# A change to a kernel

A Trainium2 kernel in raw Bass. Each change is traced through the code before it is run; then its result is given, and at the end why.

## The inputs

From the reference program:

~~~python
D_MODEL = 1024
BATCH = 1
SEQ = 1024
DEPTH = 1
DEC_BATCH = 8
DEC_SEQ = 1
PAST_LEN = 8192
PAGE_SIZE = 128
MIX_WIDTH = D_MODEL
A_WIDTH = 3 * MIX_WIDTH // 8
A_HEADS = 4
A_HEAD_DIM = A_WIDTH // A_HEADS
CHUNK = 128
B_WIDTH = 3 * MIX_WIDTH // 8
B_BLOCKS = 8
B_BLOCK_DIM = B_WIDTH // B_BLOCKS
CONV_WIDTH = 4
LRU_C = 8.0
C_WIDTH = MIX_WIDTH - A_WIDTH - B_WIDTH
C_HEADS = 4
C_HEAD_DIM = C_WIDTH // C_HEADS
N_MEM = 256
IN_WIDTH = 3 * A_WIDTH + 2 * B_WIDTH + 2 * C_WIDTH
EPS = 1e-6
kernel_name = "hymba_gmlp_rglru_memxattn_step"
_drawn_inputs = setup_inputs
def setup_inputs(seed: int = 0) -> dict:
    key = jax.random.key(seed)
    ks = jax.random.split(key, 32)
    f32 = jnp.float32
    nrm = lambda k, s, sc: jax.random.normal(k, s, f32) * sc
    a_init = jax.random.uniform(ks[20], (DEPTH, B_WIDTH), f32, 0.9, 0.999)
    return {
        "x_prompt": nrm(ks[0], (BATCH, SEQ, D_MODEL), 1.0),
        "x_sample": nrm(ks[1], (DEC_BATCH, DEC_SEQ, D_MODEL), 1.0),
        "mem_prompt": nrm(ks[2], (BATCH, N_MEM, D_MODEL), 1.0),
        "cache_mem_k": nrm(ks[3], (DEPTH, DEC_BATCH, N_MEM, C_HEADS, C_HEAD_DIM), 1.0),
        "cache_mem_v": nrm(ks[4], (DEPTH, DEC_BATCH, N_MEM, C_HEADS, C_HEAD_DIM), 1.0),
        "state_conv": nrm(ks[5], (DEPTH, DEC_BATCH, CONV_WIDTH - 1, B_WIDTH), 1.0),
        "state_h": nrm(ks[6], (DEPTH, DEC_BATCH, B_WIDTH), 0.5),
        "g_pre": 1.0 + nrm(ks[7], (DEPTH, D_MODEL), 0.02),
        "g_post": 1.0 + nrm(ks[8], (DEPTH, D_MODEL), 0.02),
        "w_in": nrm(ks[9], (DEPTH, D_MODEL, IN_WIDTH), D_MODEL ** -0.5),
        "w_out": nrm(ks[10], (DEPTH, MIX_WIDTH, D_MODEL), MIX_WIDTH ** -0.5),
        "g_v": 1.0 + nrm(ks[11], (DEPTH, A_WIDTH), 0.02),
        "w_s": nrm(ks[12], (DEPTH, A_HEADS, CHUNK, CHUNK), CHUNK ** -0.5),
        "b_s": 1.0 + nrm(ks[13], (DEPTH, A_HEADS, CHUNK), 0.02),
        "w_conv": nrm(ks[14], (DEPTH, CONV_WIDTH, B_WIDTH), CONV_WIDTH ** -0.5),
        "b_conv": nrm(ks[15], (DEPTH, B_WIDTH), 0.01),
        "w_a": nrm(ks[16], (DEPTH, B_BLOCKS, B_BLOCK_DIM, B_BLOCK_DIM), B_BLOCK_DIM ** -0.5),
        "b_a": nrm(ks[17], (DEPTH, B_WIDTH), 0.01),
        "w_x": nrm(ks[18], (DEPTH, B_BLOCKS, B_BLOCK_DIM, B_BLOCK_DIM), B_BLOCK_DIM ** -0.5),
        "b_x": nrm(ks[19], (DEPTH, B_WIDTH), 0.01),
        "lru_lambda": jnp.log(a_init) - jnp.log1p(-a_init),
        "g_mem": 1.0 + nrm(ks[21], (DEPTH, D_MODEL), 0.02),
        "w_mk": nrm(ks[22], (DEPTH, D_MODEL, C_WIDTH), D_MODEL ** -0.5),
        "w_mv": nrm(ks[23], (DEPTH, D_MODEL, C_WIDTH), D_MODEL ** -0.5),
    }
def setup_inputs(seed=0):
    import zlib
    import numpy as np
    out = dict(_drawn_inputs(seed))
    spreads = {}
    factors = {'g_post': 38.735,
     'g_v': 25.641,
     'b_s': 45.084,
     'b_a': 22.797,
     'b_x': 8.0,
     'g_mem': 20.508,
     'cache_mem_k': 3.904,
     'cache_mem_v': 3.118}
    for name, (base, spread) in spreads.items():
        noise = np.random.default_rng([zlib.crc32(name.encode()), seed]).standard_normal(out[name].shape)
        drawn = base * np.exp(spread * noise) if base else spread * noise
        out[name] = __import__('jax').numpy.asarray(drawn.astype(out[name].dtype))
    for name, factor in factors.items():
        out[name] = (out[name] * factor).astype(out[name].dtype)
    return out
~~~

## The kernel

This version passes the check below. Parts that the changes do not touch are left out, as marked.

~~~python
from contextlib import ExitStack
import numpy as np
import concourse.bass as bass
from concourse import mybir
F = mybir.dt.float32
R = mybir.dt.float32r
ALU = mybir.AluOpType
ACT = mybir.ActivationFunctionType
AX = mybir.AxisListType
P = 128
DM = 1024
NT, NS = 1024, 8
TT = NT + NS
KT = DM // P
NG = 3
GN = TT // NG
# ... lines 17 to 19 left out
NL = 32
EPS = 1e-6
NM, MT = 256, 2
NH, HD = 4, 64
AH, AD = 4, 96
AW = AH * AD
# ... lines 26 to 31 left out
                  ("lam", 3), ("st_conv", 72), ("st_h", 24), ("b_s", 4)):
    PAR[_name] = _at
    _at += _n
# ... lines 35 to 41 stand in the diff
    def mark(self, ins):
        ins.then_inc(self.sem, 1)
# ... lines 44 to 49 left out
def build(nc, d):
    with ExitStack() as ctx:
        def sb(name, shape, dt=F):
            return ctx.enter_context(nc.sbuf_tensor(name, shape, dt))
        def sem(name):
            return ctx.enter_context(nc.semaphore(name))
        x_hi, x_lo = sb("x_hi", [P, KT, TT], R), sb("x_lo", [P, KT, TT], R)
        w_stage = sb("w_stage", [P, 2, DM])
# ... lines 58 to 71 stand in the diff
        negm = sb("negm", [P, 4])
        sums, rsum = sb("sums", [P, 4]), sb("rsum", [P, 4])
        nsp, lt = sb("nsp", [P, 3]), sb("lt", [P, 6, 3])
        qb = sb("qb", [P, 2, NS, NH])
# ... lines 76 to 82 stand in the diff
             nc.sbuf_tensor("x_ring", [P, 2, TT], F) as x_ring, \
             nc.sbuf_tensor("probsT", [P, TT], F) as probsT:
            pass
        MIX0, Z0 = 0, KT * TT
        XR0 = Z0 + 11 * TT
        PT0 = XR0 + 2 * TT
        filled = 0
        def over(name, at, shape):
            nonlocal filled
            if at > filled:
                sb(f"gap_{name}", [P, at - filled])
# ... lines 94 to 107 stand in the diff
        w_mem = zf[:, 4 * TT:4 * TT + KT * 512].rearrange("p (k m) -> p k m", k=KT)
        mem_nat = zf[:, 8 * TT:8 * TT + MT * DM].rearrange("p (k m) -> p k m", k=MT)
# ... lines 110 to 116 stand in the diff
        y_out = zf[:, 5 * TT:5 * TT + 2 * DM].rearrange("p (c n) -> p c n", c=2)
        g_post = zf[:, 7 * TT:7 * TT + DM]
# ... lines 119 to 125 stand in the diff
        def wo_source(n):
            if n in (0, 1, 7):
# ... lines 128 to 131 left out
        par_in, rows_in, gatew_in, wsT_in, memn_in = map(sem, (
            "par_in", "rows_in", "gatew_in", "wsT_in", "memn_in"))
        memT_in = [sem(f"memT_in{i}") for i in range(4)]
        wm_in = [sem(f"wm_in{i}") for i in range(4)]
        xT_in = [sem(f"xT_in{k}") for k in range(KT)]
# ... lines 137 to 139 left out
        wo_in = [sem(f"wo_in{i}") for i in range(KT)]
        gpost_in = sem("gpost_in")
        y_stored = [sem(f"y_stored{i}") for i in range(2)]
        kv_stored, conv_stored, h_stored, vs_stored, ys_stored = map(sem, (
# ... lines 144 to 156 left out
            "sc_done", "negm_done", "p_done", "pTp_done", "pThi_done", "pTlo_done"))
        pv_done, attn_done, attnT_done, c_done = map(sem, ("pv_done", "attn_done", "attnT_done", "c_done"))
# ... lines 159 to 164 stand in the diff
         xs_in) = map(sem, (
            "oshi_done", "os_done", "ys_done", "yslo_done", "ysum_done", "yssq_done",
            "ysroot_done", "ys_ready", "xs_in"))
        vsq_done, vsum_done, vroot_done, vr_done, vn_done = map(sem, (
            "vsq_done", "vsum_done", "vroot_done", "vr_done", "vn_done"))
        gasig_done, ga_done, gar_done = map(sem, ("gasig_done", "ga_done", "gar_done"))
        sp_done, mix_done, mT_done, a_done = map(sem, ("sp_done", "mix_done", "mT_done", "a_done"))
        decay_done, rest_done, root_b_done, scan_done, placed = map(sem, (
            "decay_done", "rest_done", "root_b_done", "scan_done", "placed"))
# ... lines 174 to 184 left out
        def _(sp):
# ... lines 186 to 194 left out
            for k in range(KT):
# ... lines 196 to 199 left out
                sp.dma_start(mixT[:, k, :], d["xT"][:, k, :]).then_inc(xT_in[k], 16)
            sp.wait_ge(wlo_done, 1)
            load_w(2, 0)
            for i in range(4):
                kk = slice(2 * i, 2 * i + 2)
                sp.dma_start(memT[:, kk, :], d["memT"][:, kk, :]).then_inc(memT_in[i], 16)
                sp.dma_start(w_mem[:, kk, :], d["w_mem"][:, kk, :]).then_inc(wm_in[i], 16)
            sp.dma_start(mem_nat, d["mem_nat"]).then_inc(memn_in, 16)
            sp.wait_ge(wlo_done, 2)
# ... lines 209 to 215 stand in the diff
                    load_w(i * 2 + (4 + u), u)
            sp.wait_ge(kv_done, 2)
            sp.dma_start(d["o_kv"], kv[:, :, :]).then_inc(kv_stored, 16)
# ... lines 219 to 261 left out
            sp.dma_start(x_s, d["x_all"][TT - NL:TT, :]).then_inc(xs_in, 16)
# ... lines 263 to 273 left out
            sp.dma_start(d["o_y"][NT:TT, :], y_s[NL - NS:NL].rearrange("p a b -> p (a b)")).then_inc(ys_stored, 16)
# ... lines 275 to 283 left out
            sp.wait_ge(kv_stored, 16)
# ... lines 285 to 288 left out
        def _(pe):
# ... lines 290 to 325 left out
            pe.wait_ge(xsum_done, KT - 1)
# ... lines 327 to 355 left out
            with pe.Fori(0, 4) as i:
                for u in range(2):
# ... lines 358 to 374 left out
                    for h in range(NH):
                        if h % 2 == 0:
                            pe.wait_ge(pTlo_done, s * 2 + (h // 2 + 1))
                        for mt in range(MT):
                            pT = slice((2 * h + mt) * P, (2 * h + mt + 1) * P)
                            pe.matmul(ps[:, 7, h * 2 * HD:(h + 1) * 2 * HD], probsT_hi[:, pT], v_hl[:, mt, h, :],
                                      start=(mt == 0), stop=(mt == 1), skip_group_check=True)
                            last = pe.matmul(ps[:, 7, h * 2 * HD:h * 2 * HD + HD], probsT_lo[:, pT],
                                             v_hl[:, mt, h, 0:HD], start=False, stop=True,
                                             skip_group_check=True)
# ... lines 385 to 387 left out
                    for t in range(2):
                        last = pe.transpose(ps[:, 7, t * P:(t + 1) * P],
# ... lines 390 to 416 stand in the diff
                if c == 1:
                    pe.wait_ge(c_done, 8)
                if c >= 2:
                    pe.wait_ge(vt_used, c - 1)
                for j in range(3):
                    last = pe.transpose(ps[:, 6 + c % 2, j * P:(j + 1) * P],
                                        zT[:, 5 + j, col0(c):col0(c) + P], ident[:, :])
# ... lines 424 to 433 stand in the diff
                    for t in range(2):
                        last = pe.matmul(ps[:, 5, mt * 32 + n * NH:mt * 32 + (n + 1) * NH],
                                         cache_ring[:, n % 6, t * NM + mt * P:t * NM + (mt + 1) * P],
                                         qb[:, t, n, :], start=(t == 0), stop=(t == 1))
                last.then_inc(cache_read, 1)
            def sample_values(n):
                part = NS + n
                pe.wait_ge(c_in[part % 6], 16 * (part // 6 + 1))
                for t in range(2):
                    at = (t * NS + n) * NH
# ... lines 444 to 516 left out
            def product(u, k, n, x):
                ok, cols = slice(k * P, (k + 1) * P), slice(n * 512, (n + 1) * 512)
# ... lines 519 to 525 left out
            for x, k in enumerate(K_ORDER):
                for n in range(2):
                    cols = slice(n * 512, (n + 1) * 512)
# ... lines 529 to 544 left out
        def _(act):
            own = Tally(act, act_own)
            def split_w(m, slot, arrived):
# ... lines 548 to 550 left out
                act.activation(w_hi[:, slot, :], w_stage[:, slot, :], ACT.Copy).then_inc(whi_done, 1)
# ... lines 552 to 556 left out
            act.activation(w_hi[:, 0, 0:WF], w_stage[:, 0, 0:WF], ACT.Copy).then_inc(wfirsthi_done, 1)
            act.wait_ge(par_in, 16)
            for k in range(KT):
                if k == 1:
                    act.wait_ge(w_in[0], 16)
                    act.activation(w_hi[:, 0, WF:DM], w_stage[:, 0, WF:DM], ACT.Copy).then_inc(whi_done, 1)
# ... lines 563 to 565 left out
                act.activation(x_hi[:, k, :], mixT[:, k, :], ACT.Copy, scale=pc("g_pre", k)).then_inc(xhi_done, 1)
            for k in range(KT):
                act.wait_ge(xlo_done, k + 1)
                act.activation(mixT[:, k, :], mixT[:, k, :], ACT.Square).then_inc(xsq_done, 1)
# ... lines 570 to 574 left out
            act.wait_ge(xsum_done, KT - 1)
            for i in range(4):
                kk = slice(2 * i, 2 * i + 2)
                act.wait_ge(memg_done, i + 1)
                act.activation(memT_hi[:, kk, :], memT[:, kk, :], ACT.Copy).then_inc(mhi_done, 1)
                act.wait_ge(wm_in[i], 16)
                act.activation(w_mem_hi[:, kk, :], w_mem[:, kk, :], ACT.Copy).then_inc(mhi_done, 1)
# ... lines 582 to 592 left out
            for mt in range(MT):
                act.activation(kv[:, mt, :], ps[:, 3 + mt, :], ACT.Copy, scale=rstd[:, mt:mt + 1]).then_inc(kv_done, 1)
            act.wait_ge(kv_done, 2)
            act.activation(v_hl[:, :, :, 0:HD], kv[:, :, 256:512].rearrange("p m (h n) -> p m h n", h=NH),
                           ACT.Copy).then_inc(vhi_done, 1)
            def split_q(c0, slot):
                for hh in range(2):
                    r = slice(hh * HD, (hh + 1) * HD)
                    act.activation(q_st[r, slot, hh, :, :], zT[r, 0:2, bass.ds(c0, P)], ACT.Copy).then_inc(qhi_done, 1)
# ... lines 602 to 604 left out
            for src in range(2):
                for hh in range(2):
                    r, to = slice(hh * HD, (hh + 1) * HD), (hh + src) % 2
                    act.activation(k_hh[to * HD:(to + 1) * HD, hh, :, :],
                                   ps[r, 5, :].rearrange("p (t n) -> p t n", t=2), ACT.Copy,
                                   scale=-HD ** -0.5).then_inc(khi_done, 1)
            for j in range(2):
                act.wait_ge(z_used, 3 * (T_GC + j + 1))
                act.activation(sig_c[j], mixT[:, 6 + j, :], ACT.Sigmoid).then_inc(gcsig_done, 1)
            def attention(s):
# ... lines 615 to 622 left out
                for b in range(2):
                    act.wait_ge(pTp_done, s * 2 + (b + 1))
                    act.activation(probsT_hi[:, b * 512:(b + 1) * 512], ps[:, 5 + b, :],
                                   ACT.Copy).then_inc(pThi_done, 1)
# ... lines 627 to 631 left out
                    split_w(i * 2 + (ATT0 + 2 + v), v, i * 16 + 64)
                    attention(i * 2 + (v + 1))
# ... lines 634 to 639 stand in the diff
                    act.wait_ge(gate_done, n + 1)
                    act.activation(dst[:, g * GN:(g + 1) * GN], ps[:, 3 + n % 3, 0:GN], ACT.Sigmoid,
                                   bias=pc(bias, j)).then_inc(gate_used, 1)
            def decay(j):
                act.wait_ge(gate_used, 6 * (j + 1))
                act.wait_ge(placed, 2 * j)
                act.activation(s_th, s_r, ACT.Tanh, scale=nsp[:, j:j + 1]).then_inc(decay_done, 1)
                act.activation(s_a2, s_r, ACT.Exp, scale=lt[:, 5, j:j + 1]).then_inc(decay_done, 1)
                act.wait_ge(decay_done, 3 * j + 2)
# ... lines 649 to 655 stand in the diff
            def root_b(j):
                act.wait_ge(rest_done, j + 1)
# ... lines 658 to 660 left out
            for j in range(2):
                act.wait_ge(z_used, 3 * (T_GA + j + 1))
                act.activation(zT[:, 9 + j, :], mixT[:, j, :], ACT.Sigmoid).then_inc(gasig_done, 1)
            act.wait_ge(pTp_done, 16)
            act.wait_ge(qb_done, 4)
            act.wait_ge(conv_done, 3)
# ... lines 667 to 679 stand in the diff
            split_tile(14)
            act.wait_ge(vsum_done, 9)
            act.activation(rstdv[:, :], ssv[:, :], ACT.Sqrt, scale=1.0 / AD, bias=eps[:, :]).then_inc(vroot_done, 1)
# ... lines 683 to 688 stand in the diff
            split_tile(15)
            act.wait_ge(scan_done, 2)
            gate_sigmoids(1, 0)
            act.wait_ge(snegm_done, 1)
            act.wait_ge(kv_stored, 16)
            act.activation(p_s, ps[0:32, 5, 0:NM], ACT.Exp, bias=sst[:, 1:2], scale=HD ** -0.5,
                           accum_out=sst[:, 2:3]).then_inc(sp_exp, 1)
            gate_sigmoids(1, 1)
            gate_sigmoids(1, 2)
            place(0)
            split_tile(16)
            decay(1)
# ... lines 701 to 706 stand in the diff
                act.wait_ge(gbm_done, g)
                act.activation(s_sig, zT[:, 8 + g, :], ACT.Sigmoid).then_inc(gbsig_done, 1)
                act.wait_ge(scan_done, 4)
                gate_sigmoids(2, g)
# ... lines 711 to 715 left out
            def split_o(c0, slot):
                act.activation(o_hi[:, slot, :].rearrange("p (k n) -> p k n", k=KT),
                               mixT[:, :, bass.ds(c0, P)], ACT.Copy).then_inc(ohi_done, 1)
            def y_stats(c, u):
# ... lines 720 to 722 left out
                act.activation(probs[:, 0:DM].rearrange("p (a b) -> p a b", a=2), ps[:, 3 * u:3 * u + 2, :],
                               ACT.Square, accum_out=sy[:, u:u + 1]).then_inc(ysq_done, 1)
# ... lines 725 to 732 left out
            for n, k in enumerate(K_ORDER):
# ... lines 734 to 738 left out
                act.activation(wo_hi[:, k, 0:DM], wo_source(n), ACT.Copy).then_inc(wohi_done, 1)
# ... lines 740 to 742 left out
            act.activation(o_s[:, :, 0:NL], mixT[:, :, TT - NL:TT], ACT.Copy).then_inc(oshi_done, 1)
# ... lines 744 to 746 left out
            act.activation(probsT[0:NL, 0:DM].rearrange("p (a b) -> p a b", a=2), ps[NL:2 * NL, 6:8, :],
                           ACT.Copy).then_inc(yslo_done, 1)
            act.wait_ge(ysum_done, 1)
            act.wait_ge(ysq_done, 1)
            act.activation(probs[0:NL, 0:DM].rearrange("p (a b) -> p a b", a=2), y_s, ACT.Square,
                           accum_out=sy[0:NL, 2:3]).then_inc(yssq_done, 1)
            act.wait_ge(yssq_done, 1)
            act.activation(sy[0:NL, 3:4], sy[0:NL, 2:3], ACT.Sqrt, scale=1.0 / DM,
                           bias=eps[0:NL, :]).then_inc(ysroot_done, 1)
# ... lines 756 to 769 left out
        def _(pool):
            def low_w(m, slot):
                pool.wait_ge(whi_done, m + 1)
                pool.tensor_tensor(w_lo[:, slot, :], w_stage[:, slot, :], w_hi[:, slot, :].bitcast(F),
                                   ALU.subtract).then_inc(wlo_done, 1)
            pool.memset(ident[:, :], 0.0).then_inc(const_set, 1)
# ... lines 776 to 779 left out
            pool.memset(ones[:, :], 1.0).then_inc(const_set, 1)
# ... lines 781 to 783 left out
            for i in range(4):
                kk = slice(2 * i, 2 * i + 2)
                pool.wait_ge(mhi_done, 2 * i + 2)
                pool.tensor_tensor(w_mem_lo[:, kk, :], w_mem[:, kk, :], w_mem_hi[:, kk, :].bitcast(F),
                                   ALU.subtract).then_inc(wmlo_done, 1)
            low_w(3, 1)
            pool.wait_ge(wsT_in, 16)
            pool.affine_select(out=wsT[:, :, :], in_=wsT[:, :, :], compare_op=ALU.is_ge, fill=0.0, base=0,
                               pattern=[[0, AH], [1, P]], channel_multiplier=-1).then_inc(w_masked, 1)
            low_w(4, 0)
            pool.wait_ge(q_done, 2)
            with pool.Fori(0, 4) as i:
                for u in range(2):
# ... lines 797 to 799 left out
                    for hh in range(2):
                        r, to = slice(hh * HD, (hh + 1) * HD), slice((1 - hh) * HD, (2 - hh) * HD)
                        pool.tensor_tensor(q_st[to, u, hh, :, :], zT[r, 0:2, bass.ds(i * (2 * P) + u * P, P)],
                                           q_st[r, u, hh, :, :].bitcast(F), ALU.subtract).then_inc(qc_done, 1)
# ... lines 804 to 810 stand in the diff
                pool.tensor_tensor(mixT[:, j, :], mixT[:, j, :], rstdB[:, :], ALU.mult).then_inc(gar_done, 1)
            low_w(13, 1)
# ... lines 813 to 823 left out
            def low_o(c0, slot):
                pool.tensor_tensor(o_lo[:, slot, :].rearrange("p (k n) -> p k n", k=KT),
                                   mixT[:, :, bass.ds(c0, P)],
                                   o_hi[:, slot, :].bitcast(F).rearrange("p (k n) -> p k n", k=KT),
                                   ALU.subtract).then_inc(o_done, 1)
            def add_x(c, u, arrived):
                pool.wait_ge(y_used, c + 2)
                pool.wait_ge(x_in[u], arrived)
                pool.tensor_tensor(y_out[:, u, :], y_out[:, u, :], x_ring[:, u, 0:DM], ALU.add).then_inc(y_ready, 1)
# ... lines 833 to 835 left out
            pool.tensor_tensor(o_s[:, :, NL:2 * NL], mixT[:, :, TT - NL:TT], o_s[:, :, 0:NL].bitcast(F),
                               ALU.subtract).then_inc(os_done, 1)
# ... lines 838 to 846 left out
        def _(dve):
            own = Tally(dve, dve_own)
            def evac(m, g, dst):
                dve.wait_ge(z_done, m * 3 + (g + 1))
                dve.tensor_tensor(dst, ps[:, g, 0:GN], rstdB[:, g * GN:(g + 1) * GN], ALU.mult).then_inc(z_used, 1)
            def raw(m, g, dst):
                dve.wait_ge(z_done, m * 3 + (g + 1))
                dve.tensor_copy(dst, ps[:, 3 * m + g, 0:GN]).then_inc(z_used, 1)
# ... lines 855 to 863 left out
            low_w(0, slice(0, WF)).then_inc(wfirstlo_done, 1)
            for k in range(KT):
                if k in (1, 2):
                    dve.wait_ge(whi_done, k)
                    low_w(k - 1, slice(WF, DM) if k == 1 else slice(0, DM)).then_inc(wlo_done, 1)
                dve.wait_ge(xhi_done, k + 1)
                dve.scalar_tensor_tensor(x_lo[:, k, :], mixT[:, k, :], pc("g_pre", k), x_hi[:, k, :].bitcast(F),
                                         ALU.mult, ALU.subtract).then_inc(xlo_done, 1)
            for k in range(1, KT):
                dve.wait_ge(xsq_done, k + 1)
                dve.tensor_tensor(probs[:, :], mixT[:, 0, :] if k == 1 else probs[:, :], mixT[:, k, :],
                                  ALU.add).then_inc(xsum_done, 1)
# ... lines 876 to 881 left out
            for i in range(4):
                kk = slice(2 * i, 2 * i + 2)
                dve.wait_ge(memT_in[i], 16)
                dve.tensor_tensor(memT[:, kk, :], memT[:, kk, :],
                                  pc("g_mem", 2 * i, 2).unsqueeze(2).broadcast_to([P, 2, NM]), ALU.mult).then_inc(memg_done, 1)
                dve.wait_ge(mhi_done, 2 * i + 1)
                dve.tensor_tensor(memT_lo[:, kk, :], memT[:, kk, :], memT_hi[:, kk, :].bitcast(F),
                                  ALU.subtract).then_inc(mlo_done, 1)
# ... lines 890 to 902 left out
            for hh in range(2):
                r = slice(hh * HD, (hh + 1) * HD)
                for to in range(2):
                    dve.scalar_tensor_tensor(k_ll[to * HD:(to + 1) * HD, hh, :, :],
                                             ps[r, 5, :].rearrange("p (t n) -> p t n", t=2), -HD ** -0.5,
                                             k_hh[r, hh, :, :].bitcast(F), ALU.mult, ALU.subtract).then_inc(klo_done, 1)
# ... lines 909 to 919 left out
            def attend(m, s, c0, dst, between=(None,) * 3):
# ... lines 921 to 928 left out
                for b in range(2):
                    half = slice(b * 512, (b + 1) * 512)
                    dve.wait_ge(pThi_done, s * 2 + (b + 1))
                    dve.tensor_tensor(probsT_lo[:, half], ps[:, 5 + b, :], probsT_hi[:, half].bitcast(F),
                                      ALU.subtract).then_inc(pTlo_done, 1)
# ... lines 934 to 943 left out
                dve.tensor_tensor(by_head, by_head, rsum[:, :].unsqueeze(2).broadcast_to([P, NH, HD]), ALU.mult).then_inc(attn_done, 1)
# ... lines 945 to 948 left out
                cols = mixT[:, 6:8, bass.ds(c0, P)]
                dve.tensor_tensor(cols, ps[:, 7, 0:256].rearrange("p (t n) -> p t n", t=2), cols,
                                  ALU.mult).then_inc(c_done, 1)
            def convolve(j):
# ... lines 953 to 959 left out
                def first():
# ... lines 961 to 966 left out
                def third():
                    own.wait()
                    tap(3).then_inc(conv_done, 1)
# ... lines 970 to 980 left out
            def decay_rates():
                dve.wait_ge(elam_done, 1)
                own.link(dve.tensor_scalar(lt[:, 3, :], lt[:, 1, :], 2.0, None, ALU.add))
# ... lines 984 to 987 left out
                for n in range(15, 2, -2):
                    own.link(dve.scalar_tensor_tensor(lt[:, 5, :], lt[:, 5, :], 1.0 / n, lt[:, 4, :], ALU.add, ALU.mult))
                own.link(dve.scalar_tensor_tensor(lt[:, 5, :], lt[:, 5, :], 1.0, lt[:, 3, :], ALU.add, ALU.mult))
# ... lines 991 to 1006 stand in the diff
                dve.scalar_tensor_tensor(s_th, s_a2, 1.0, s_th, ALU.add, ALU.mult).then_inc(rest_done, 1)
            def scan(j):
# ... lines 1009 to 1011 left out
                dve.tensor_tensor_scan(s_th[:, 0:NT], s_r[:, 0:NT], s_i[:, 0:NT], 0.0, ALU.mult, ALU.add).then_inc(scan_done, 1)
                own.link(dve.tensor_tensor(s_th[:, NT:TT], s_r[:, NT:TT], pc("st_h", 8 * j, 8), ALU.mult))
                dve.tensor_tensor(s_th[:, NT:TT], s_th[:, NT:TT], s_i[:, NT:TT], ALU.add).then_inc(scan_done, 1)
# ... lines 1015 to 1023 left out
            for q, (c0, n) in enumerate(((0, 4), (4, 4), (8, 1))):
                vv = v_tok[:, c0:c0 + n, :].rearrange("p c (h n) -> p (c h) n", h=AH)
                dve.tensor_tensor(vv, vv, rstdv[:, 16 * q:16 * q + 4 * n].unsqueeze(2).broadcast_to([P, 4 * n, AD]),
                                  ALU.mult).then_inc(vr_done, 1)
            dve.wait_ge(rows_in, 16)
            for q, (c0, n) in enumerate(((0, 4), (4, 4), (8, 1))):
# ... lines 1030 to 1037 stand in the diff
            for g in range(NG):
                evac(14, g, zT[:, 9, grp(g)])
                if g == 0:
                    dve.wait_ge(s2_done, 1)
                    own.link(dve.tensor_reduce(sst[:, 0:1], ps[0:32, 5, 0:NM], AX.X, ALU.max))
                    dve.tensor_scalar(sst[:, 1:2], sst[:, 0:1], -HD ** -0.5, None, ALU.mult).then_inc(snegm_done, 1)
                if g == 2:
                    dve.wait_ge(sp_exp, 1)
                    own.link(dve.reciprocal(sst[:, 3:4], sst[:, 2:3]))
                    dve.tensor_scalar(p_s, p_s, sst[:, 3:4], None, ALU.mult).then_inc(sp_norm, 1)
                for c in range(3 * g, 3 * g + 3):
                    vc = v_tok[:, c, :].rearrange("p (h n) -> p h n", h=AH)
                    if c < NCH:
                        dve.wait_ge(sp_done, c + 1)
                        dve.tensor_tensor(vc, ps[:, 6 + c % 2, 0:AW].rearrange("p (h n) -> p h n", h=AH),
                                          pc("b_s", 0, 4).unsqueeze(2).broadcast_to([P, AH, AD]), ALU.add).then_inc(mix_done, 1)
                    else:
                        dve.wait_ge(vn_done, 3)
                        dve.wait_ge(vs_stored, 16)
                        own.link(dve.tensor_tensor(vc, vc, rows[:, AW:AW + 4].unsqueeze(2).broadcast_to([P, AH, AD]), ALU.mult))
# ... lines 1058 to 1063 stand in the diff
                    dve.wait_ge(mT_done, c + 1)
                    n, a = (P, 0) if c < NCH else (NS, P - NS)
                    dve.tensor_tensor(mixT[:, 0:3, c * P:c * P + n],
# ... lines 1067 to 1072 stand in the diff
                dve.wait_ge(z_done, 3 * m + g + 1)
                dve.tensor_tensor(out, ps[:, g, 0:GN], out, ALU.mult).then_inc(z_used, 1)
            dve.wait_ge(a_done, 9)
            def close_b(j):
                dve.wait_ge(placed, 2 * (j + 1))
                dve.wait_ge(gbm_done, j + 1)
                dve.tensor_tensor(mixT[:, 3 + j, :], mixT[:, 3 + j, :], zT[:, 8 + j, :], ALU.mult).then_inc(b_done, 1)
# ... lines 1080 to 1091 left out
            def low_wo(n):
                k = K_ORDER[n]
                dve.wait_ge(wohi_done, n + 1)
                dve.tensor_tensor(wo_lo[:, k, 0:DM], wo_source(n), wo_hi[:, k, 0:DM].bitcast(F),
                                  ALU.subtract).then_inc(wo_done, 1)
# ... lines 1097 to 1121 left out
            dve.tensor_tensor(y_s, ps[0:NL, 6:8, :], probsT[0:NL, 0:DM].rearrange("p (a b) -> p a b", a=2),
                              ALU.add).then_inc(ysum_done, 1)
# ... lines 1124 to 1128 left out
            dve.tensor_tensor(y_s, y_s, x_s.rearrange("p (a b) -> p a b", a=2), ALU.add).then_inc(ys_ready, 1)
# ... lines 1130 to 1140 left out
            for n in range(2):
                dve.wait_ge(ysq_half, n + 1)
                if n == 0:
                    dve.tensor_scalar(sl[:, 0:1], sl[:, 0:1], 1.0 / DM, EPS, ALU.mult, ALU.add).then_inc(yms_done, 1)
# ... lines 1145 to 1148 left out
            for n in range(2):
                dve.scalar_tensor_tensor(y_out[:, 0, halves[n]], y_out[:, 0, halves[n]], ry[:, 0:1],
                                         x_ring[:, 0, halves[n]], ALU.mult, ALU.add).then_inc(y_last, 1)
_OUTS = {"o_y": [TT, DM], "o_kv": [P, MT, 512], "o_conv": [P, 3, 3 + NS], "o_st": [P, 72],
         "o_h": [P, 3, 1 + NS], "o_vs": [NS, AW]}
def kernel(**inputs):
# ... lines 1155 to 1163 left out
    cuts = {"u": 0, "v": AW, "ga": 2 * AW, "xb": 3 * AW, "gb": 4 * AW, "q": 5 * AW, "gc": 5 * AW + 256}
    order = [("q", 2), ("gc", 2), ("xb", 3), ("v", 3), ("ga", 3), ("gb", 3), ("u", 3)]
    cols = np.concatenate([w_in[:, cuts[n]:cuts[n] + P * t] for n, t in order], axis=1)
    w_tiles = cols.reshape(KT, P, N_TILES, P).transpose(2, 1, 0, 3).reshape(N_TILES, P, DM)
    st = a["state_conv"][0].transpose(2, 1, 0).reshape(3, P, 3, NS).transpose(1, 0, 2, 3).reshape(P, 72)
    sh = a["state_h"][0].T.reshape(3, P, NS).transpose(1, 0, 2).reshape(P, 24)
    wc = a["w_conv"][0].T.reshape(3, P, 4).transpose(1, 0, 2).reshape(P, 12)
# ... lines 1171 to 1183 stand in the diff
        "w_mem": tiles(np.concatenate([a["w_mk"][0], a["w_mv"][0]], axis=1)),
        "w_tiles": w_tiles,
# ... lines 1186 to 1188 left out
        "rows": np.concatenate([a["g_v"][0], a["w_s"][0, :, 0, 0], a["b_s"][0, :, 0]]),
        "wsT": a["w_s"][0].transpose(2, 0, 1),
        "gate_w": gate_w,
# ... lines 1192 to 1215 left out
~~~

## The check

Each version is built for the chip and then run in the instruction-level simulator with its race detector on. The run must end, and the outputs must be finite and agree with the reference within bounds. A version can fail by a data race, a semaphore race, a deadlock, NaN or inf, wrong values, a read of memory that it has not written, or a refusal by the build. The simulator fills memory that was never written with NaN and refuses most reads of bytes that still belong to an earlier tile.

## Change 1, to the kernel above

~~~diff
--- before.py
+++ after.py
@@ -35,7 +35,8 @@
 N_PAR = _at
 K_ORDER = [3, 4, 5, 6, 7, 0, 1, 2]
 MIX_BANKS = (6, 7, 4)
-GATE_PAIRS = [(0, 0), (1, 0), (0, 1), (1, 1), (2, 1), (1, 2), (2, 2)]
+GD, GS = 3 * P, 5 * 32
+GW = GD + GS + P
 class Tally:
     def __init__(self, eng, sem):
         self.eng, self.sem, self.base, self.k = eng, sem, 0, 0
@@ -58,14 +59,19 @@
         w_hi, w_lo = sb("w_hi", [P, 2, DM], R), sb("w_lo", [P, 2, DM], R)
         rstdB = sb("rstdB", [P, TT])
         probs = sb("probs", [P, TT])
-        kv = sb("kv", [P, MT, 512])
+        with nc.sbuf_tensor("kv", [P, MT, 512], F) as kv:
+            pass
+        s02 = sb("s02", [P, TT], R)
         small_T = sb("small_T", [P, 2, 64])
         rows = sb("rows", [P, AW + 8])
-        gate_w = sb("gate_w", [P, 2, len(GATE_PAIRS), P])
+        with nc.sbuf_tensor("gate_w", [P, 2, GW], F) as gate_w:
+            pass
+        gw_lo, gw_hi = sb("gw_lo", [P, 2, GW], R), sb("gw_hi", [P, 2, GW], R)
         wsT = sb("wsT", [P, AH, P])
-        ident, ones = sb("ident", [P, P]), sb("ones", [P, P])
+        ident = sb("ident", [P, P])
         eps = sb("eps", [P, 1])
         attn = sb("attn", [P, NM])
+        ones = attn[:, 0:P]
         par = sb("par", [P, N_PAR])
         ssq, rstd = sb("ssq", [P, MT]), sb("rstd", [P, MT])
         ssv, rstdv = sb("ssv", [P, 36]), sb("rstdv", [P, 36])
@@ -76,7 +82,7 @@
         sy, ry, sl = sb("sy", [P, 4]), sb("ry", [P, 2]), sb("sl", [P, 2])
         sst = sb("sst", [32, 4])
         h_last = sb("h_last", [P, 3, NS + 1])
-        o_s = sb("o_s", [P, KT, 2 * NL], R)
+        o_s = s02[:, 0:KT * 2 * NL].rearrange("p (k n) -> p k n", k=KT)
         ps = ctx.enter_context(nc.psum_tensor("ps", [P, 8, 512], F))
         with nc.sbuf_tensor("mixT", [P, KT, TT], F) as mixT, \
              nc.sbuf_tensor("zT", [P, 11, TT], F) as zT, \
@@ -94,14 +100,20 @@
             filled = at + int(np.prod(shape[1:]))
             return sb(name, shape, R)
         memT_hi = over("memT_hi", MIX0, [P, KT, NM])
-        w_mem_hi = over("w_mem_hi", MIX0 + 2 * TT, [P, KT, 512])
+        w_mem_r = over("w_mem_r", MIX0 + 2 * TT, [P, 4 * TT])
+        w_mem_hi = w_mem_r[:, 0:KT * 512].rearrange("p (k n) -> p k n", k=KT)
+        xc_lo = [w_mem_r[:, (1 + j) * TT:(2 + j) * TT] for j in range(3)]
         memT_lo = over("memT_lo", Z0 + 2 * TT, [P, KT, NM])
         w_mem_lo = over("w_mem_lo", Z0 + 4 * TT, [P, KT, 512])
-        k_hh = over("k_hh", Z0 + 8 * TT, [P, 2, 2, NM])
-        q_st = over("q_st", Z0 + 8 * TT + 1024, [P, 2, 2, 2, P])
-        probsT_lo = over("probsT_lo", Z0 + 8 * TT + 2048, [P, 1024])
-        v_hl = over("v_hl", XR0, [P, MT, NH, 2 * HD])
-        k_ll = over("k_ll", XR0 + 1024, [P, 2, 2, NM])
+        z_r = over("z_r", Z0 + 8 * TT, [P, 3 * TT])
+        k_hh = z_r[:, 0:1024].rearrange("p (a b n) -> p a b n", a=2, b=2)
+        q_st = z_r[:, 1024:2048].rearrange("p (u a b n) -> p u a b n", u=2, a=2, b=2)
+        probsT_lo = z_r[:, 2048:3072]
+        x_r = over("x_r", XR0, [P, 2 * TT])
+        v_hl = x_r[:, 0:1024].rearrange("p (m h n) -> p m h n", m=MT, h=NH)
+        k_ll = x_r[:, 1024:2048].rearrange("p (a b n) -> p a b n", a=2, b=2)
+        xc_hi = [z_r[:, 0:TT], z_r[:, 2 * TT:3 * TT], x_r[:, 0:TT]]
+        strips = (s02[:, :], x_r[:, TT:2 * TT], s02[:, :])
         probsT_hi = over("probsT_hi", PT0, [P, 1024])
         zf = zT[:, :, :].rearrange("p a b -> p (a b)")
         memT = zf[:, 2 * TT:2 * TT + KT * NM].rearrange("p (k m) -> p k m", k=KT)
@@ -110,7 +122,7 @@
         xf = x_ring[:, :, :].rearrange("p a b -> p (a b)")
         sig_c = (zT[:, 3, :], zT[:, 4, :])
         v_tok = zf[:, TT:TT + 9 * AW].rearrange("p (c n) -> p c n", c=9)
-        v_sq = xf[:, 0:4 * AW].rearrange("p (c n) -> p c n", c=4)
+        v_sq = xf[:, 0:2 * AW].rearrange("p (c n) -> p c n", c=2)
         cache_ring = zf[:, 5 * TT:5 * TT + 6 * 512].rearrange("p (c n) -> p c n", c=6)
         wo_early = zf[:, TT:TT + 4 * DM].rearrange("p (c n) -> p c n", c=4)
         x_s, y_s = zT[0:NL, 8, 0:DM], kv[0:NL, :, :]
@@ -119,7 +131,7 @@
         s_r, s_i, s_th = zT[:, 0, :], probs[:, :], probsT[:, :]
         s_a2, s_sig = x_ring[:, 0, :], x_ring[:, 1, :]
         sT_s = small_T[:, 0, :]
-        p_s = kv[0:32, 0, 0:NM]
+        p_s = attn[0:32, :]
         pT_s = small_T[:, 1, :].rearrange("p (m n) -> p m n", m=2)
         o_hi, o_lo = w_hi, w_lo
         wo_hi, wo_lo = x_hi, x_lo
@@ -159,6 +171,7 @@
         lam_done, elam_done, nsp_done, conv_done = map(sem, ("lam_done", "elam_done", "nsp_done", "conv_done"))
         gate_done, gate_used, vt_done, vt_used = map(sem, ("gate_done", "gate_used", "vt_done", "vt_used"))
         ixc_done, gbm_done = sem("ixc_done"), sem("gbm_done")
+        ghi_done, glo_done, xc_done = sem("ghi_done"), sem("glo_done"), sem("xc_done")
         q_done = sem("q_done")
         y_half, ysq_half, yg_half, y_last, x_free = map(sem, ("y_half", "ysq_half", "yg_half", "y_last", "x_free"))
         (oshi_done, os_done, ys_done, yslo_done, ysum_done, yssq_done, ysroot_done, ys_ready,
@@ -209,7 +222,7 @@
             load_w(3, 1)
             sp.dma_start(rows[:, :], d["rows"].partition_broadcast(P)).then_inc(rows_in, 16)
             sp.dma_start(wsT[:, :, :], d["wsT"]).then_inc(wsT_in, 16)
-            sp.dma_start(gate_w[:, :, :, :], d["gate_w"]).then_inc(gatew_in, 16)
+            sp.dma_start(gate_w[:, :, :], d["gate_w"]).then_inc(gatew_in, 16)
             with sp.Fori(0, 4) as i:
                 for u in range(2):
                     sp.wait_ge(wlo_done, i * 2 + (3 + u))
@@ -390,27 +403,25 @@
                                             attn[:, t * P:(t + 1) * P], ident[:, :])
                     last.then_inc(attnT_done, 1)
             def gates(j, g):
+                pe.wait_ge(glo_done, 6 + j)
                 for gate in range(2):
                     n = (j * 3 + g) * 2 + gate
                     if n >= 3:
                         pe.wait_ge(gate_used, n - 2)
-                    pairs = [(x, kin) for x, (kin, out) in enumerate(GATE_PAIRS) if out == j]
                     if n == 8:
                         pe.wait_ge(sp_exp, 1)
-                    cols, bank = slice(g * GN, (g + 1) * GN), 3 + n % 3
-                    x = GATE_PAIRS.index((j, j))
-                    last = pe.matmul(ps[:, bank, 0:GN], gate_w[:, gate, x, :], mixT[:, 3 + j, cols],
-                                     start=True, stop=True)
-                    for x, kin in pairs:
-                        if kin != j:
-                            r, c = (slice(96, 128), slice(0, 32)) if kin < j else (slice(0, 32), slice(96, 128))
-                            last = pe.matmul(ps[c, bank, 0:GN], gate_w[r, gate, x, c], mixT[r, 3 + kin, cols],
-                                             start=False, stop=True, skip_group_check=True)
-                    last.then_inc(gate_done, 1)
+                    cols, out = slice(g * GN, (g + 1) * GN), ps[:, 3 + n % 3, 0:GN]
+                    own_w = slice(j * P, (j + 1) * P)
+                    at = (GD + 32, GD + GS, GD)[j]
+                    next_w = slice(at, at + P)
+                    pe.matmul(out, gw_hi[:, gate, own_w], xc_hi[j][:, cols], start=True, stop=False)
+                    pe.matmul(out, gw_hi[:, gate, own_w], xc_lo[j][:, cols], start=False, stop=False)
+                    pe.matmul(out, gw_lo[:, gate, own_w], xc_hi[j][:, cols], start=False, stop=False)
+                    pe.matmul(out, gw_hi[:, gate, next_w], strips[j][:, cols], start=False, stop=False)
+                    pe.matmul(out, gw_lo[:, gate, next_w], strips[j][:, cols], start=False,
+                              stop=True).then_inc(gate_done, 1)
             def col0(c):
                 return min(c * P, LASTC)
-            pe.wait_ge(conv_done, 3)
-            pe.wait_ge(gatew_in, 16)
             pe.wait_ge(p_done, 32)
             pe.wait_ge(pTlo_done, 16)
             def v_transpose(c):
@@ -424,10 +435,17 @@
                 last.then_inc(vt_done, 1)
             for g in range(NG):
                 gemm(12, g, 0)
-                v_transpose(3 * g)
-                v_transpose(3 * g + 1)
-                gates(0, g)
-                v_transpose(3 * g + 2)
+                if g == 0:
+                    v_transpose(0)
+                    v_transpose(1)
+                else:
+                    v_transpose(4 * g - 2)
+                    v_transpose(4 * g - 1)
+                    gates(0, g - 1)
+                    v_transpose(4 * g)
+                    if g == 1:
+                        v_transpose(5)
+            gates(0, 2)
             def sample_scores(n):
                 pe.wait_ge(c_in[n % 6], 16 * (n // 6 + 1))
                 for mt in range(MT):
@@ -634,6 +652,16 @@
             split_q(7 * P, 1)
             split_tile(12)
             attention(7)
+            act.wait_ge(gatew_in, 16)
+            act.activation(gw_hi[:, :, :], gate_w[:, :, :], ACT.Copy).then_inc(ghi_done, 1)
+            act.wait_ge(conv_done, 3)
+            act.wait_ge(kv_stored, 16)
+            for to, first, last in ((s02[:, :], 1, 1), (strips[1], 2, 0)):
+                for r, j in ((slice(0, 32), first), (slice(96, 128), last)):
+                    act.activation(to[r], mixT[r, 3 + j, :], ACT.Copy).then_inc(ghi_done, 1)
+            def split_xc(j):
+                act.activation(xc_hi[j], mixT[:, 3 + j, :], ACT.Copy).then_inc(ghi_done, 1)
+            split_xc(0)
             def gate_sigmoids(j, g):
                 for gate, (dst, bias) in enumerate(((s_r, "b_a"), (s_i, "b_x"))):
                     n = (j * 3 + g) * 2 + gate
@@ -649,7 +677,6 @@
                 act.activation(s_r, s_r, ACT.Exp, scale=nsp[:, j:j + 1]).then_inc(decay_done, 1)
             def place(j):
                 act.wait_ge(scan_done, 2 * (j + 1))
-                act.wait_ge(gate_done, 6 * min(j + 2, 3))
                 act.wait_ge(ixc_done, j + 1)
                 act.activation(mixT[:, 3 + j, :], s_th, ACT.Copy).then_inc(placed, 1)
                 act.activation(h_last[:, j, :], s_th[:, NT - 1:TT], ACT.Copy).then_inc(placed, 1)
@@ -667,13 +694,14 @@
             act.wait_ge(conv_stored, 48)
             for g in range(NG):
                 for c in range(3 * g, 3 * g + 3):
-                    if c % 3 == 2:
-                        gate_sigmoids(0, g)
+                    if c in (4, 8):
+                        gate_sigmoids(0, c // 4 - 1)
                     act.wait_ge(vt_done, c + 1)
-                    if c >= 4:
-                        act.wait_ge(vsum_done, c - 3)
-                    act.activation(v_sq[:, c % 4, :], ps[:, 6 + c % 2, 0:AW], ACT.Square).then_inc(vsq_done, 1)
+                    if c >= 2:
+                        act.wait_ge(vsum_done, c - 1)
+                    act.activation(v_sq[:, c % 2, :], ps[:, 6 + c % 2, 0:AW], ACT.Square).then_inc(vsq_done, 1)
                     act.activation(v_tok[:, c, :], ps[:, 6 + c % 2, 0:AW], ACT.Copy).then_inc(vt_used, 1)
+            gate_sigmoids(0, 2)
             act.wait_ge(z_used, 3 * T_GB)
             act.wait_ge(pv_done, NCH)
             act.activation(s_th, mixT[:, 2, :], ACT.Sigmoid).then_inc(gasig_done, 1)
@@ -683,6 +711,7 @@
             act.wait_ge(ga_done, 3)
             act.wait_ge(nsp_done, 1)
             decay(0)
+            split_xc(1)
             root_b(0)
             act.wait_ge(cache_read, NS)
             act.activation(sT_s, ps[:, 5, 0:64], ACT.Copy).then_inc(s1c_done, 1)
@@ -701,6 +730,7 @@
             act.wait_ge(s3_done, 1)
             act.activation(small_T[:, 1, :], ps[:, 5, 0:64], ACT.Copy).then_inc(s3c_done, 1)
             root_b(1)
+            split_xc(2)
             split_tile(17)
             for g in range(NG):
                 act.wait_ge(z_used, 3 * (T_GB + g + 1))
@@ -804,7 +834,11 @@
                         pool.wait_ge(qc_done, s * 2 + (hh + 1))
                     low_w(m + 1, 1 - u)
             def keep_xc(j):
+                pool.wait_ge(gate_done, 6 * (j + 1))
+                pool.tensor_tensor(mixT[:, 3 + j, :], xc_hi[j].bitcast(F), xc_lo[j].bitcast(F),
+                                   ALU.add).then_inc(xc_done, 1)
                 pool.wait_ge(gate_used, 6 * (j + 1))
+                pool.wait_ge(xc_done, j + 1)
                 pool.tensor_tensor(s_i, s_i, mixT[:, 3 + j, :], ALU.mult).then_inc(ixc_done, 1)
             def times_rstd(j):
                 pool.wait_ge(ga_done, j + 1)
@@ -991,16 +1025,33 @@
                 own.link(dve.tensor_scalar(lt[:, 2, :], lt[:, 2, :], 0.0, -LRU_C, ALU.max, ALU.mult))
                 own.link(dve.scalar_tensor_tensor(nsp[:, :], lt[:, 5, :], -2.0 * LRU_C, lt[:, 2, :], ALU.mult, ALU.add))
                 dve.tensor_scalar(lt[:, 5, :], nsp[:, :], 2.0, None, ALU.mult).then_inc(nsp_done, 1)
+            def gate_weights():
+                dve.wait_ge(ghi_done, 1)
+                dve.tensor_tensor(gw_lo[:, :, :], gate_w[:, :, :], gw_hi[:, :, :].bitcast(F),
+                                  ALU.subtract).then_inc(glo_done, 1)
+                for n, (r, to) in enumerate(((slice(0, 32), slice(32, 64)), (slice(96, 128), slice(64, 96)))):
+                    dve.wait_ge(ghi_done, 2 + n)
+                    dve.tensor_tensor(s02[to, :], mixT[r, 4, :], s02[r, :].bitcast(F),
+                                      ALU.subtract).then_inc(glo_done, 1)
             for m in (10, 11):
                 attend(m, m - ATT0, (m - ATT0) * P, lambda g: mixT[:, m - 10, grp(g)],
-                       (None, decay_rates if m == 10 else None, None))
+                       (None, decay_rates, None) if m == 10 else (None, None, gate_weights))
+            for n, (r, to, j) in enumerate(((slice(0, 32), slice(32, 64), 2), (slice(96, 128), slice(64, 96), 0))):
+                dve.wait_ge(ghi_done, 4 + n)
+                dve.tensor_tensor(strips[1][to], mixT[r, 3 + j, :], strips[1][r].bitcast(F),
+                                  ALU.subtract).then_inc(glo_done, 1)
+            def low_xc(j):
+                dve.wait_ge(ghi_done, 6 + j)
+                dve.wait_ge(glo_done, 5 + j)
+                dve.tensor_tensor(xc_lo[j], mixT[:, 3 + j, :], xc_hi[j].bitcast(F), ALU.subtract).then_inc(glo_done, 1)
+            low_xc(0)
             def gate_a(j):
                 dve.wait_ge(gasig_done, j + 1)
                 dve.tensor_tensor(mixT[:, j, :], mixT[:, j, :], (zT[:, 9, :], zT[:, 10, :], s_th)[j],
                                   ALU.mult).then_inc(ga_done, 1)
             def v_sums(c):
                 dve.wait_ge(vsq_done, c + 1)
-                dve.tensor_reduce(ssv[:, 4 * c:4 * c + 4], v_sq[:, c % 4, :].rearrange("p (h n) -> p h n", h=AH),
+                dve.tensor_reduce(ssv[:, 4 * c:4 * c + 4], v_sq[:, c % 2, :].rearrange("p (h n) -> p h n", h=AH),
                                   AX.X, ALU.add).then_inc(vsum_done, 1)
             def rest(j):
                 dve.wait_ge(decay_done, 3 * (j + 1))
@@ -1030,8 +1081,10 @@
                 dve.wait_ge(vr_done, q + 1)
                 dve.tensor_tensor(v_tok[:, c0:c0 + n, :], v_tok[:, c0:c0 + n, :],
                                   rows[:, 0:AW].unsqueeze(1).broadcast_to([P, n, AW]), ALU.mult).then_inc(vn_done, 1)
+            dve.wait_ge(xc_done, 1)
             evac(13, 0, zT[:, 8, grp(0)])
             rest(0)
+            low_xc(1)
             evac(13, 1, zT[:, 8, grp(1)])
             scan(0)
             evac(13, 2, zT[:, 8, grp(2)])
@@ -1058,6 +1111,7 @@
                         dve.tensor_tensor(vc, vc, rows[:, AW + 4:AW + 8].unsqueeze(2).broadcast_to([P, AH, AD]),
                                           ALU.add).then_inc(mix_done, 1)
             dve.wait_ge(gar_done, 3)
+            dve.wait_ge(xc_done, 2)
             for g in range(NG):
                 evac(15, g, zT[:, 10, grp(g)])
                 for c in range(3 * g, 3 * g + 3):
@@ -1067,6 +1121,7 @@
                                       ps[:, MIX_BANKS[c % 3], 0:AW].rearrange("p (j n) -> p j n", j=3)[:, :, a:a + n],
                                       mixT[:, 0:3, c * P:c * P + n], ALU.mult).then_inc(a_done, 1)
             rest(1)
+            low_xc(2)
             scan(1)
             def times_u(m, g):
                 out = mixT[:, m - T_U, grp(g)]
@@ -1171,13 +1226,17 @@
     par = np.concatenate([per_part(a["g_pre"][0]), per_part(a["g_mem"][0]), wc, per_part(a["b_conv"][0]),
                           per_part(a["b_a"][0]), per_part(a["b_x"][0]), per_part(a["lru_lambda"][0]),
                           st, sh, a["b_s"][0].T], axis=1)
-    gate_w = np.zeros((P, 2, len(GATE_PAIRS), P), np.float32)
+    gate_w = np.zeros((P, 2, GW), np.float32)
     for n, name in enumerate(("w_a", "w_x")):
         full = np.zeros((AW, AW), np.float32)
         for b in range(8):
             full[48 * b:48 * b + 48, 48 * b:48 * b + 48] = a[name][0, b]
-        for x, (kin, out) in enumerate(GATE_PAIRS):
-            gate_w[:, n, x] = full[kin * P:(kin + 1) * P, out * P:(out + 1) * P]
+        for j in range(3):
+            gate_w[:, n, j * P:(j + 1) * P] = full[j * P:(j + 1) * P, j * P:(j + 1) * P]
+        for at, low, high, out in ((GD, 128, 224, 256), (GD + GS - 32, 128, 224, 96), (GD + GS, 256, 96, 128)):
+            width = P if out == 128 else 32
+            for r, k in ((0, low), (32, low), (64, high), (96, high)):
+                gate_w[r:r + 32, n, at:at + width] = full[k:k + 32, out:out + width]
     arrays = {
         "par": par,
         "memT": tiles(a["mem_prompt"][0].T),
~~~

### Trace

1. Hunks in order.
- `GATE_PAIRS` becomes `GD`=384, `GS`=160, `GW`=672.
- Allocation: `s02` lies over `kv`, `gw_lo` over `gate_w`, and `gw_hi` is new. `ones` becomes `attn[:, 0:P]` and `o_s` lies in `s02`.
- Overlays: `w_mem_r`, `z_r` and `x_r` give `xc_lo`, `xc_hi` and `strips[1]`.
- `v_sq` drops to 2 slots and `p_s` moves to `attn`.
- New semaphores are `ghi_done`, `glo_done`, `xc_done`; the SP load of `gate_w` changes shape.
- PE: `gates` uses five matmuls into bank 3+n%3, and the `v_transpose` order changes.
- ACT: weight, strip and `split_xc` copies; one wait in `place` is removed.
- Pool: `keep_xc` rebuilds `mixT[3+j]`.
- DVE: `gate_weights`, `low_xc`, and two `xc_done` waits.
- Host: packing of `gate_w`.

2. Space, per partition. x_hi/x_lo 66048, w_stage 8192, w_hi/w_lo 16384, rstdB and probs 8256, s02 4128, small_T 512, rows 1568, gw 10752, wsT 2048, ident 512, attn 1024, par 560, the small ones about 850, and the 22·TT region 90816. The sum is about 211650 bytes. The Trainium skill's SBUF page gives about 208 KiB, or 212992. Rounding the small tensors to 32 bytes adds roughly 320, so the total still fits.

3. Does the packing give the right products? Blocks are 48 wide, so block 2 is channels 96..143 and block 5 is 240..287.
- j=0 reads columns 416..543. Only 512..543 are filled, from `full[128:160, 96:128]`, which land on outputs 96..127.
- j=1 reads 544..671, with rows 256..287 and 96..127.
- j=2 reads 384..511, filled in 384..415 for outputs 256..287.
- `s02` holds tile 1 rows 0..31 and 96..127 as high parts, with lows at 32..63 and 64..95. `strips[1]` holds tile 2 rows 0..31 and tile 0 rows 96..127. The packed rows repeat in that same order, so the values agree.
- Each group starts with `start=True` over all 128 partitions and the same columns, so nothing stale is accumulated.

4. Counts. `ghi_done` goes: weights 1, s02 2 and 3, strips[1] 4 and 5, then `split_xc` 6, 7, 8. `glo_done` goes: weights 1, strips 2 to 5, `low_xc` 6, 7, 8. `gates(j)` waits `glo_done` 6+j, and DVE had waited for each high part first. All of them match.

5. Can the new transpose order stall? PE runs vt0, vt1, then vt2, vt3, gates(0,0), vt4, vt5, then vt6, vt7, gates(0,1), vt8, gates(0,2). ACT does c=0..3, sigmoids(0,0), c=4..7, sigmoids(0,1), c=8, sigmoids(0,2). vt5 needs `vt_used` 4, given by c=3. vt6 needs 5, given by c=4, whose preceding sigmoids already have gates(0,0). n=3 needs `gate_used` 1. The order moves forward. The DVE order of `v_sums` is left out; slot c%2 is protected by `vsum_done` c-1.

6. Are `s02` and `strips[1]` free when ACT writes them? `act.wait_ge(kv_stored, 16)` closes the store. `strips[1]` covers `k_ll`, whose score matmuls for s=7 precede the exponentials of `attention(7)`, though that wait is in left-out lines. `xc_hi[0]` covers `k_hh` and the first 8 words of `q_st`, under the same condition. `p_s` over `attn` comes after `snegm_done`, which follows every `attend` on DVE. The last reader of `ones` is not printed in full; its known use precedes `rstdB`.

7. `xc_lo[j]` is element for element `mixT[:, 3+j, :]`, since w_mem_r starts at 2·TT and adds (1+j)·TT. Does anything read the full value while only the low part is there? The multiply in `keep_xc` waits `xc_done` j+1, and the strips were copied before `low_xc(0)`. `place(j)` waits `ixc_done`, which follows the rebuild after `gate_done` 6(j+1). The removed `gate_done` wait in `place` is therefore covered: neighbours now read strips.

8. How long must each `xc_hi[j]` live? Its last reader is the Pool add `xc_hi[j].bitcast(F), xc_lo[j].bitcast(F)`, after `gate_done` 6(j+1).
- j=0: zT row 8. The next writer is `evac(13, 0, zT[:, 8, ...])`, behind `dve.wait_ge(xc_done, 1)`.
- j=1: zT row 10. The next writer is `evac(15, ...)`, behind `dve.wait_ge(xc_done, 2)`. The sigmoid in row 10 was consumed before ACT passed `ga_done` 3, ahead of `split_xc(1)`.
- j=2: `x_r[:, 0:TT]`, the same bytes as `x_ring[:, 0, :]`, which is `s_a2`.

9. The start of j=2 first. `decay(1)` wrote `s_a2`, `rest(1)` read it, and `root_b(1)` waits `rest_done` 2 before `split_xc(2)`. The write is safe.

10. Now its end. `decay(2)` runs `act.wait_ge(gate_used, 18)`, `act.wait_ge(placed, 4)`, Tanh into `s_th`, then `act.activation(s_a2, s_r, ACT.Exp, ...)`. That Exp overwrites `xc_hi[2]`. `gate_used` 18 is ACT's own increment; it proves PE has finished the matmuls. `placed` 4 is also ACT's, after `scan_done` 4 and `ixc_done` 2. Neither shows that Pool has finished its third add, which increments `xc_done` to 3. The add's own wait is for `gate_done` 18 alone, and Pool is an independent engine.

11. Is there an indirect order? `xc_done` 3 is awaited only by Pool itself. `ixc_done` 3 is awaited on ACT by `place(2)`, which needs `scan_done` 6 and so comes after `decay(2)`. The call lines 711 to 715 are left out, but the printed body of `decay` has no such wait, and no DVE wait on `xc_done` 3 is printed. Pool's read and ACT's write stay unordered, even if the Tanh usually gives Pool enough time.

12. The rest, briefly. `s_sig` lies over `strips[1]`, but it is written after `decay(1)` had `gate_used` 12. `o_s` in `s02` is written once `mixT` is final, past the gates; `y_s` follows the sample matmuls through `yslo_done`. The DVE strip subtractions take both inputs from one quadrant.

13. Weighing: arithmetic, counts, space and the first two lifetimes hold. The third lifetime lacks the guard the other two received, and a race detector would be expected to report it whatever the timing. The forecast is a data race on `x_ring[:, 0, :]` between Pool's `keep_xc(2)` read and ACT's `decay(2)` Exp. The remaining doubt is a wait in the unseen call lines.

Verdict before the run: it fails with a data race (chance of passing: 14 in 100).

### Result

The version failed with a data race.

~~~text
RaceCondition: Single-core race (core 0)
READ(x_r) without proper synchronization with prior op WRITE(x_ring) which is Activation instruction #192, but this READ is only synchronized with Activation instructions through #190.
Prior Instruction I-2428 : ACT Activation out=[dt.float32@x_ring_set:[[2064, 128], [1, 1032]]] in=[dt.float32@zT_set:[[11352, 128], [1, 1032]], 0, dt.float32@lt_set+17:[[18, 128], [1, 1]], 0] func=ActivationFunctionType.Exp  update:S[decay_done]++1
Current Instruction I-2660 :  PL TensorTensor wait:S[gate_done]>=18 out=[dt.float32@mixT_set+5160:[[8256, 128], [1, 1032]]] in=[dt.float32@x_r_set:[[2064, 128], [1, 1032]], dt.float32@w_mem_r_set+3096:[[4128, 128], [1, 1032]]] op=AluOpType.add  update:S[xc_done]++1
~~~

## Trying a fix

Step 10 found it. Prior I-2428 is the `s_a2` Exp of `decay(2)`, writing `x_ring`; current I-2660 is the third `keep_xc` add, reading the same `x_r` bytes after `gate_done` 18. Activation must await `xc_done` 3 before that Exp; no other printed overwrite of an `xc_hi` lacks its guard.

~~~diff
--- before.py
+++ after.py
@@ -673,4 +673,6 @@
                 act.wait_ge(placed, 2 * j)
                 act.activation(s_th, s_r, ACT.Tanh, scale=nsp[:, j:j + 1]).then_inc(decay_done, 1)
+                if j == 2:
+                    act.wait_ge(xc_done, 3)
                 act.activation(s_a2, s_r, ACT.Exp, scale=lt[:, 5, j:j + 1]).then_inc(decay_done, 1)
                 act.wait_ge(decay_done, 3 * j + 2)
~~~

The third add reads `xc_hi[2]` and raises `xc_done` to 3, so the Exp now follows that read. The add needs `gate_done` 18, which PE reaches before the last sigmoids. A deadlock would need earlier Pool work to depend on this Exp or later Activation work; synchronization only through #190 makes that unlikely. No count or allocation changes. A later lifetime in left-out lines could still hide a second race, so some doubt remains. Chance of passing: 85 in 100.

The patched version passed the check.

The pass confirms that the order `xc_done` 3 before the `s_a2` Exp of `decay(2)` removes the reported race and brings no deadlock; the patched version was not run on a chip. The patch cures the fault. It adds one order, the Exp after Pool's third add, which the shared bytes require. Where `keep_xc(2)` stands in Pool's queue is in left-out lines; the pass shows that nothing ahead of it waits for this Exp.

## Why change 1 failed

Two engines touching the same bytes, at least one of them writing, need an order between them, made by one wait or a chain of waits; the rule comes from the message and the code. Before the change `x_ring[:, 0, :]` held no gate operand, so `s_a2` had no such Pool read to wait for.

The Trainium skill's architecture page states that engines run in parallel and synchronize only through semaphores, so a chip could feed Exp values into the rebuilt `mixT[:, 5, :]`.

The trace in hindsight. Steps 10 and 11 decided it, and their reading of the waits holds. The remark in step 11 that the Tanh usually gives Pool enough time had no support, and the message, which lists the Exp as the prior instruction, speaks against it; the forecast did not rest on it. Step 5 left the order of `v_sums` open, step 6 leaned on unprinted waits in `attention(7)` and on the last reader of `ones`, and steps 11 and 13 on the unseen call lines of `decay(2)`. The message settles that last doubt, since no wait there orders the Exp against Pool's add. The patched version's pass shows that the check found no fault at the other places.

To carry over. When new operands are laid over scratch buffers in a loop over j, list for each j the last reader of the overlay on each engine and the next writer of those bytes. Require that the writer is ordered after each reader's completion; a count that shows only that a different engine has finished reading does not cover it.
